# A change to a kernel

A Trainium2 kernel in raw Bass. Each change is traced through the code before it is run; then its result is given, and at the end why.

## The inputs

From the reference program:

~~~python
D_MODEL = 1024
BATCH = 1
SEQ = 512
DEPTH = 1
MEM_LEN = 256
A_HEADS = 8
A_HEAD_DIM = 64
A_WIDTH = A_HEADS * A_HEAD_DIM
MOBA_BLOCK = 256
MOBA_TOPK = 3
Q_BLOCK = 128
G_HEADS = 4
G_WIDTH = D_MODEL - A_WIDTH
G_HEAD_V = G_WIDTH // G_HEADS
G_KEY_WIDTH = G_WIDTH // 2
G_HEAD_K = G_KEY_WIDTH // G_HEADS
G_GATE_RANK = 16
G_GATE_NORM = 16.0
G_CHUNK = 64
MIX_WIDTH = A_WIDTH + G_WIDTH
IN_SPLITS = (A_WIDTH, A_WIDTH, A_WIDTH, G_KEY_WIDTH, G_KEY_WIDTH, G_WIDTH, G_GATE_RANK, G_WIDTH)
IN_COLS = 3 * A_WIDTH + 2 * G_KEY_WIDTH + G_WIDTH + G_GATE_RANK + G_WIDTH
X_HEADS = 4
X_HEAD_DIM = D_MODEL // X_HEADS
D_FF = 4 * D_MODEL
RP_BUCKETS = 32
RP_MAX_DIST = 128
EPS = 1e-6
GMLP_WIDTH = 512
GMLP_GROUPS = 4
GMLP_GROUP_DIM = GMLP_WIDTH // GMLP_GROUPS
CHUNK = 128
ATTN_PATTERNS = ((128, 1), (512, 4), (2048, 16))
N_ATTN_GROUPS = len(ATTN_PATTERNS)
HEADS_PER_GROUP = 4
HEAD_DIM = 128
ATTN_GROUP_WIDTH = HEADS_PER_GROUP * HEAD_DIM
ROPE_DIM = HEAD_DIM // 4
def setup_inputs(seed=0):
    out = dict(first_inputs(seed))
    for name, value in second_inputs(seed + 1).items():
        if name != "x":
            out[name + "_2"] = value
    return out
def setup_inputs(seed=0):
    import zlib
    import numpy as np
    out = dict(_drawn_inputs(seed))
    spreads = {}
    factors = {'norm_xattn': 8.0,
     'norm_mem': 6.001,
     'b_gate_2': 8.0,
     'ln_v_bias_2': 5.854,
     'norm_mlp': 3.855}
    for name, (base, spread) in spreads.items():
        noise = np.random.default_rng([zlib.crc32(name.encode()), seed]).standard_normal(out[name].shape)
        drawn = base * np.exp(spread * noise) if base else spread * noise
        out[name] = __import__('jax').numpy.asarray(drawn.astype(out[name].dtype))
    for name, factor in factors.items():
        out[name] = (out[name] * factor).astype(out[name].dtype)
    return out
~~~

## The kernel

This version passes the check below. Parts that the changes do not touch are left out, as marked.

~~~python
import math
from contextlib import ExitStack
from itertools import chain
import numpy as np
import concourse.bass as bass
from concourse import mybir
F32 = mybir.dt.float32
F32R = mybir.dt.float32r
I32 = mybir.dt.int32
ACT = mybir.ActivationFunctionType
ALU = mybir.AluOpType
AX = mybir.AxisListType
P = 128
T = 512
TT = T // P
D = 1024
KC = D // P
M = 256
MT = M // P
A_HEADS, A_DIM = 8, 64
G_HEADS, G_DK, G_DV, G_RANK = 4, 64, 128, 16
G_NORM = 16.0
X_HEADS, X_DIM = 4, 256
FF = 4096
CHUNKS = FF // T
B_HEADS, B_DIM = 4, 128
PATTERNS = 3
RADIUS = 64
ROPE_DIM = 32
ROPE_THETA = 500000.0
EPS = 1e-6
MASKED = -1e30
RP_BUCKETS, RP_MAX_DIST = 32, 128
LEVELS = (64, 32, 16, 8, 4, 2, 1)
WORDS = 1024
NEAR = 2 * P
REL = 3 * P
COLS = {}
# ... lines 39 to 44 left out
NCOLS = _at
W_IN = dict(qa=0, ka=512, va=1024, glaqk=1536, vg=2048, glr=2560, rg=2576)
def mlp_order():
    return ([("up", 0)] + [x for c in range(0, CHUNKS - 2, 2)
                           for x in (("up", c + 1), ("down", c), ("up", c + 2), ("down", c + 1))]
            + [("up", CHUNKS - 1), ("down", CHUNKS - 2), ("down", CHUNKS - 1)])
# ... lines 51 to 68 left out
GROUPS = stream_groups()
TILES = 4 * len(GROUPS)
RAW = 2
# ... lines 72 to 78 left out
        self.out, self.major, self.src, self.dst = out, major, src, dst
        self.rows, self.half, self.bank, self.blk, self.mid = rows, half, bank, blk, mid
        self.first, self.splits, self.tile, self.slots_free = first, splits, tile, slots_free
        self.ready, self.qk_ready, self.after = ready, qk_ready, after
        self.tiles, self.gains, self.chunks, self.row, self.row_n = tiles, gains, chunks, row, row_n
        self.of = of
        self.roped, self.packed, self.rstd, self.xn, self.hi, self.xrows, self.smax, self.merged, self.relu = (
            roped, packed, rstd, xn, hi, xrows, smax, merged, relu)
class Schedule:
    def __init__(self):
        self.items, self.body, self.open = [], None, []
        self.fills, self.counts = [0] * 8, {}
        self.group = 0
        self.last_bank = None
    def fill(self, bank):
        c = [self.fills[bank], 0]
        self.fills[bank] += 1
        if self.body is not None:
            self.open.append((c, ("bank", bank)))
        return c
    def fills_of(self, bank):
        c = [self.fills[bank], 0]
        if self.body is not None:
            self.open.append((c, ("bank", bank)))
        return c
    def count(self, name, n):
        c = [self.counts.get(name, 0), 0]
        self.counts[name] = c[0] + n
        if self.body is not None:
            self.open.append((c, ("count", name)))
        return c
    def add(self, kind, banks=(), counts=(), **more):
        fields = dict(more)
        for name, n in dict(counts).items():
            fields[name] = self.count(name, n)
        st = Step(kind, list(banks), [self.fill(b) for b in banks], **fields)
        (self.items if self.body is None else self.body).append(st)
        return st
    def begin_loop(self, turns):
        self.turns, self.body, self.open = turns, [], []
        self.before = (list(self.fills), dict(self.counts), self.group)
    def end_loop(self):
        fills, counts, group = self.before
# ... lines 122 to 134 left out
    def gemm(self, *args, **more):
        for _ in self.bank_steps(*args, **more):
            pass
    def bank_steps(self, out, major, src, rows=KC, banks=4, halves=1, ready=None, blk=0, mid=None, dst=None, p=None,
             after=None):
# ... lines 140 to 160 left out
def at(count, turn, plus=0):
    value, growth = count
    if turn is None or growth == 0:
        return value + plus
    assert value + plus > 0
    return turn * growth + (value + plus)
SIDE = (4, 5, 6, 7)
CAUSAL = [(i, k) for i in range(TT) for k in range(i + 1)]
BAND = [(i, k) for i in range(TT) for k in range(max(0, i - 1), min(TT, i + 2))]
OWN = [(i, i) for i in range(TT)]
ROW_PLACES = [(3, 0, 0, True), (2, 1, 0, False), (0, 1, 3 * P, True), (1, 2, 0, True)]
BAND_PLACES = [(1, 0, 0, True), (2, 1, 0, True), (0, 2, 0, False), (3, 2, 2 * P, True)]
PAIRS = [(j, i) for i in range(TT) for j in range(i)]
def make_schedule():
    s = Schedule()
    s.applied = [None] * TT
    def go(steps, n):
        for _ in range(n):
            next(steps, None)
    def scale_rms(src, tt, at_):
        if at_ == "evac":
            at_ = ready()
        return s.add("scale_rms", src=src, n=tt, ready=at_, after=s.applied[tt] if at_ == "rows" else None)
    def scale_by(src, tt):
        st = s.add("scale", counts={"rstd": 1, "xn": 1}, src=src, n=tt)
        if tt == 0:
            s.scaled = st.xn
    def scale(src, tt, at_):
        scale_rms(src, tt, at_)
        scale_by(src, tt)
    def transposed(tiles, gains, dst, src):
        chunks = [4, 5, 6, 7, 0, 1, 2, 3] if src == "mix" else list(range(KC))
        st = s.add("turn", range(KC), {"hi": KC}, tiles=tiles, gains=gains, dst=dst, src=src, chunks=chunks,
                   ready=all_out() if src == "mix" else None)
        return [(chunks.index(c), st.fill[chunks.index(c)], 1) for c in range(KC)]
    def norm(gain, dst, tiles=TT):
        return transposed(tiles, [gain] * KC, dst, s.scaled)
    def rows_rms(name, src, tt):
        s.add("rows_rms", ready=ready(), row=name, src=src, n=tt)
    def rows_by(name, src, tt, row_n):
        st = s.add("rows", counts={"rstd": 1, "xrows": 1}, row=name, src=src, n=tt, row_n=row_n)
        s.applied[tt] = st.xrows
    def tile_by_tile(steps, work):
        for tt in range(TT):
            go(steps, 1)
            work(tt)
    def ready():
        return [(b, s.fills_of(b), 0) for b in range(4)]
    def all_out():
        return [(b, s.fills_of(b), 0) for b in range(8)]
    def filled_by(st):
        return [(b, f, 1) for b, f in zip(st.banks, st.fill)]
    def run_mlp(dst, act_ready, work):
        def up(act_ready, c):
            s.gemm("up", "T", "act", ready=act_ready, mid=c % 2)
        def down(mid_ready, c):
            s.gemm("add", "tok", "mid", rows=4, halves=2, ready=mid_ready, mid=c % 2, dst=dst)
# ... lines 218 to 230 left out
        steps = s.bank_steps("add", "tok", "mid", rows=4, halves=2, ready=odd, mid=1, dst=dst)
        go(steps, TT)
        tile_by_tile(steps, work)
    for tt in range(TT):
# ... lines 235 to 241 left out
    go(steps, 4)
    qk_ready = ready()
    s.glr = s.add("glr", (4,))
    s.add("gate", (5, 6), qk_ready=qk_ready)
    s.gemm("vg", "tok", "act")
    near_ready = filled_by(s.add("flip", SIDE))
    steps = chain(s.bank_steps("rg", "tok", "act"), s.bank_steps("qa", "T", "act"), s.bank_steps("ka", "T", "act"),
                  s.bank_steps("va", "tok", "act"))
    last = len(LEVELS)
    s.levels = {last: s.add("level", SIDE, n=last, qk_ready=qk_ready)}
    for n in range(last):
        go(steps, 1 if n == 0 else 2)
        s.levels[n] = s.add("level", SIDE[n % 2 * 2:n % 2 * 2 + 2], n=n, ready=all_out())
        if n == 0:
            s.add("farprep")
        if n == last - 2:
            s.add("farmid")
    go(steps, 1)
    s.add("far", [SIDE[n % 4] for n in range(len(PAIRS))])
    go(steps, 1)
    s.add("glaout", SIDE)
    go(steps, 16)
    act_free = ready()
    qk = [s.add("sa_qk", (4, 5, 6), {"smax": 4}, h=0, ready=near_ready + act_free),
          s.add("sa_qk", (0, 1, 2), {"smax": 4}, h=1)]
    t = [s.add("sa_t", qk[h].banks, h=h, ready=filled_by(qk[h])) for h in range(2)]
    for tt in range(MT):
        scale("mem", tt, "mem")
    for h in range(2):
        s.add("sa_pv", ((7, 3)[h],), h=h, ready=filled_by(t[h]))
    mem_ready = norm("norm_mem", "memT", MT)
    steps = chain(s.bank_steps("kx", "T", "memT", ready=mem_ready, blk=0), s.bank_steps("kx", "T", "memT", blk=1),
                  s.bank_steps("vx", "tok", "memT", banks=2, blk=0), s.bank_steps("vx", "tok", "memT", banks=2, blk=1))
    for h in range(2, A_HEADS):
        qk = s.add("sa_qk", (4, 5, 6), {"smax": 4}, h=h)
        go(steps, 1)
        t = s.add("sa_t", (4, 5, 6), h=h, ready=filled_by(qk))
        go(steps, 1)
        s.add("sa_pv", (7,), h=h, ready=filled_by(t))
    go(steps, 16)
    s.add("reload", ready=ready())
    mix_ready = transposed(TT, [None] * 4 + ["g_norm"] * 4, "mid", "mix")
    s.gemm("add", "tok", "mid", ready=mix_ready, dst="x", blk=0, after="x_back")
    tile_by_tile(s.bank_steps("add", "tok", "mid", dst="x", blk=1), lambda tt: scale("x", tt, "evac"))
    act_ready = norm("norm_xattn", "act")
    s.gemm("qx", "T", "act", ready=act_ready, blk=0)
    half_done = ready()
    steps = s.bank_steps("qx", "T", "act", blk=1)
    s.add("ca_qk", (4, 5), {"smax": 1}, h=0, ready=half_done)
    go(steps, 1)
    t = [s.add("ca_t", (6, 7), h=0)]
    go(steps, 1)
    pv = [s.add("ca_pv", (4, 5), {"hi": 2}, h=0, ready=filled_by(t[0]))]
    s.add("ca_qk", (6, 7), {"smax": 1}, h=1)
    go(steps, 1)
    t.append(s.add("ca_t", (4, 5), h=1))
    s.add("ca_qk", (6, 7), {"smax": 1}, h=2, ready=ready()[0:2])
    go(steps, 1)
    s.add("ca_qk", (2, 3), {"smax": 1}, h=3, ready=ready()[2:4])
    t.append(s.add("ca_t", (0, 1), h=2))
    pv.append(s.add("ca_pv", (4, 5), {"hi": 2}, h=1, ready=filled_by(t[1])))
    pv.append(s.add("ca_pv", (6, 7), {"hi": 2}, h=2, ready=filled_by(t[2])))
    t.append(s.add("ca_t", (0, 1), h=3))
    pv.append(s.add("ca_pv", (4, 5), {"hi": 2}, h=3, ready=filled_by(t[3])))
    ox_ready = [r for st in pv for r in filled_by(st)]
    s.add("load2", ready=all_out())
    s.gemm("add", "tok", "mid", ready=ox_ready, dst="x", blk=0)
    tile_by_tile(s.bank_steps("add", "tok", "mid", dst="x", blk=1), lambda tt: scale("x", tt, "evac"))
    act_ready = norm("norm_mlp", "act")
    def block_end(tt):
        if tt < TT:
            rows_rms("norm_final", "x", tt)
        if tt >= 1:
            rows_by("norm_final", "x", tt - 1, 1)
        if tt >= 2:
            scale_by("x", tt - 2)
        if tt >= 1:
            scale_rms("x", tt - 1, "rows")
        if tt == TT:
            scale_by("x", TT - 1)
# ... lines 322 to 325 left out
    def project(p, ready=None):
        for dst in ("q", "k"):
            yield from s.bank_steps("rope", "T", "act", ready=ready if dst == "q" else None, dst=dst, p=p, after=roped[0])
            roped[0] = s.add("rope", counts={"roped": 1, "packed": 0}, dst=dst, p=p).roped
    go(project(0, act_ready), 16)
    for p in range(PATTERNS):
        s.gemm("v2", "tok", "act", p=p)
        v_ready, mine = ready(), roped[0]
        qk_banks = lambda h: (4, 5, 6) if p == 0 else (4 + h % 2,)
        t_banks = (4, 5, 6) if p == 0 else (6,)
        steps = project(p + 1) if p + 1 < PATTERNS else s.bank_steps("v", "tok", "act")
        qk = s.add("bt_qk", qk_banks(0), {"smax": 1}, h=0, p=p, roped=mine)
        for h in range(B_HEADS):
            go(steps, 1)
            t = s.add("bt_t", t_banks, h=h, p=p, ready=filled_by(qk))
            early = p > 0 and h + 1 < B_HEADS
            if early:
                qk = s.add("bt_qk", qk_banks(h + 1), {"smax": 1}, h=h + 1, p=p, roped=mine)
            if p + 1 < PATTERNS:
                go(steps, 1)
            s.add("bt_pv", (7,), h=h, p=p, ready=filled_by(t) + (v_ready if h == 0 else []))
            if not early and h + 1 < B_HEADS:
                qk = s.add("bt_qk", qk_banks(h + 1), {"smax": 1}, h=h + 1, p=p, roped=mine)
        go(steps, 16)
        s.add("stats", p=p, ready=all_out())
# ... lines 351 to 353 left out
    s.add("joint", ready=attended)
    s.add("lnv", counts={"rstd": 1}, ready=v_done, row_n=3)
    go(steps, 16)
    ya = s.add("spatial", SIDE)
# ... lines 358 to 361 left out
    for g in range(4):
        go(steps, 1)
        s.add("ya", counts={"hi": 1, "merged": 1}, n=g, of=ya)
    go(steps, 4)
    s.add("ybsplit", counts={"hi": 1}, ready=filled_by(ya))
    for n in range(2, 4):
        s.gemm("gate", "T", "act", blk=n)
# ... lines 369 to 372 left out
    def mixed(tt):
        if tt < TT:
            rows_rms("norm_mix_post_2", "y", tt)
            rows_by("norm_mix_post_2", "y", tt, 4)
        if tt >= 1:
            scale_rms("x", tt - 1, "rows")
            scale_by("x", tt - 1)
# ... lines 380 to 383 left out
    def end(tt):
        if tt < TT:
            rows_rms("norm_mlp_post_2", "y", tt)
        if tt >= 1:
            rows_by("norm_mlp_post_2", "y", tt - 1, 5)
# ... lines 389 to 391 left out
def two_blocks(nc, a, out):
    s = make_schedule()
    with ExitStack() as ctx:
        def sem(name):
            return ctx.enter_context(nc.semaphore(name))
        slab_bytes = 212800
        base = -(-nc.sbuf_base // 64) * 64
        ctx.enter_context(nc.sbuf_tensor("slab", [P, slab_bytes], mybir.dt.uint8, align_bytes=64))
        top = [0]
        KB = 1024
# ... lines 402 to 406 left out
        assert top[0] <= slab_bytes, top[0]
        def place(name, where, shape, dtype=F32, skip=0):
            return nc.alloc_sbuf_tensor_at(name, [P] + shape, dtype, offset=base + region[where] + skip)
        x = place("x_tok", "x", [TT, D])
        w_raw = place("w_raw", "raw", [RAW, WORDS])
# ... lines 412 to 420 left out
        def const(name, shape, dtype=F32, rows=P):
            n = int(np.prod(shape)) * 4
            t = nc.alloc_sbuf_tensor_at(name, [rows] + shape, dtype, offset=base + region["const"] + cat[0])
            cat[0] += -(-n // 32) * 32
            assert cat[0] <= 23 * KB, (name, cat[0])
            return t
        ident = const("ident", [P])
        cols = const("cols", [NCOLS])
        row = const("row", [D])
        eps = const("eps", [1])
        sumsq = const("sumsq", [16])
# ... lines 432 to 437 left out
        near = const("near", [A_HEADS, NEAR])
        bucket = place("bucket", "const", [REL], skip=cat[0] - 8 * KB)
        table = place("table", "const", [A_HEADS], skip=cat[0] - 4 * KB)
        bias_row = place("bias_row", "const", [REL], skip=cat[0] - 10 * KB)
        mirror = const("mirror", [P])
        nmax = const("nmax", [A_HEADS, TT])
# ... lines 444 to 451 left out
        pack = const("pack", [T])
        ya_sum = place("ya_sum", "const", [2, T], skip=cat[0] - 2 * KB)
        turned = const("turned", [T])
        mden = const("mden", [PATTERNS, TT, B_HEADS, 2])
# ... lines 456 to 462 left out
        vmean = const("vmean", [TT, 2])
        ws_t = place("ws_t", "const", [4, P], skip=cat[0])
        bs_row = place("bs_row", "const", [4, P], skip=cat[0] + 2 * KB)
        assert cat[0] + 4 * KB <= 23 * KB
        mem = place("mem_tok", "v", [MT, D])
# ... lines 468 to 472 left out
        qk_g = place("qk_g", "mid", [4, T])
        vg = place("vg", "mid", [TT, 4 * P], skip=8 * KB)
        sg = place("sg", "mid", [TT, 4 * P], skip=16 * KB)
        va = place("va", "mid", [TT, 4 * P], skip=24 * KB)
        g_hi = place("g_hi", "mid", [KC, P], F32R, 16 * KB)
        g_lo = place("g_lo", "mid", [KC, P], F32R, 20 * KB)
        g_raw = place("g_raw", "mid", [KC, G_RANK], skip=24 * KB)
        og = place("og", "mid", [TT, 4 * P])
        qa = place("qa", "y", [4, T])
        ka = place("ka", "y", [4, T], skip=8 * KB)
        cum = place("cum", "x", [2, T])
        ex_g = place("ex_g", "x", [2, T], skip=4 * KB)
        lev = [place(f"lev{n}", "x", [2, T], skip=(8 + 4 * n) * KB) for n in range(2)]
        near_back = place("near_back", "u", [A_HEADS, NEAR])
        a_own = place("a_own", "v", [2, TT, 2, P])
        a_far = place("a_far", "x", [2, len(PAIRS), 2, P], skip=4 * KB)
        q_far = place("q_far", "u", [2, T])
        k_far = place("k_far", "u", [2, T], skip=4 * KB)
        q_mid = place("q_mid", "x", [2, 3, P])
        square_g = nc.alloc_sbuf_tensor_at("square_g", [P, 2, T], F32, offset=base + region["const"] + phase)
        n_causal = len(CAUSAL) * P
        p_a = [place(f"p_a{n}", "act", [n_causal], skip=n * 4 * n_causal) for n in range(2)]
        pt_a = [place(f"pt_a{n}", "act", [n_causal], skip=(2 + n) * 4 * n_causal) for n in range(2)]
        o_a = place("o_a", "act", [TT, 4 * P], skip=24 * KB)
        qx = place("qx", "y", [KC, T])
        spot = lambda h: ("mid", 16 + 4 * h) if h < 2 else ("act", 4 * (h - 2))
        p_x = [place(f"p_x{h}", spot(n)[0], [TT, M], skip=spot(n)[1] * KB) for h, n in enumerate((0, 1, 0, 3))]
        pt_x = [place(f"pt_x{h}", spot(h)[0], [MT, T], skip=(spot(h)[1] + 8) * KB) for h in range(X_HEADS)]
        relu = [place(f"relu{n}", "v", [T], skip=2 * n * KB) for n in range(2)]
        square = [place(f"square{n}", "v", [T], skip=(4 + 2 * n) * KB) for n in range(2)]
        slot = lambda name, n, shape, skip=0: place(name, *(("y", shape, F32, 8 * KB * n + skip) if n < 2 else
                                                           ("uv"[n - 2], shape, F32, skip) if n < 4 else
                                                           ("mid", shape, F32, 8 * KB * (n - 4) + skip)))
        qk_b = {"q": [slot(f"q_b{p}", (6, 1, 6)[p], [B_HEADS, T]) for p in range(PATTERNS)],
                "k": [slot(f"k_b{p}", (7, 2, 7)[p], [B_HEADS, T]) for p in range(PATTERNS)]}
        n_band, n_own = len(BAND) * P, len(OWN) * P
        p_band = [slot(f"p_band{n}", 4, [n_band], n * 4 * n_band) for n in range(2)]
        p_own = [slot(f"p_own{n}", 4, [n_own], n * 4 * n_own) for n in range(2)]
        p_b = lambda st: (p_band if st.p == 0 else p_own)[st.h % 2]
        pt_band, pt_own = slot("pt_band", 4, [n_band], 8 * n_band), slot("pt_own", 4, [n_own], 8 * n_own)
        pt_b = lambda st: pt_band if st.p == 0 else pt_own
        v_b = slot("v_b", 3, [TT, 4 * P])
        u_b = [slot(f"u_b{p}", (0, 5, 1)[p], [B_HEADS, T]) for p in range(PATTERNS)]
# ... lines 516 to 519 left out
        squares = {"norm_final": y, "norm_mix_post_2": place("squares_mid", "mid", [TT, D]),
                   "norm_mlp_post_2": place("squares_act", "act", [TT, D])}
        psum = ctx.enter_context(nc.psum_tensor("banks", [P, 8, 512], F32))
        bias_dram = nc.dram_tensor("bias_dram", [A_HEADS, REL], F32).ap()
        stat_dram = nc.dram_tensor("stat_dram", [PATTERNS, T, B_HEADS * 2], F32).ap()
        share_dram = nc.dram_tensor("share_dram", [PATTERNS, T * B_HEADS], F32).ap()
# ... lines 526 to 535 left out
        xn_made = sem("xn_made")
        x_rows = sem("x_rows")
        x_in = [sem(f"x_in{tt}") for tt in range(TT)]
        mem_in, cols_in, const_in, glr_in, table_in = (sem(n) for n in ("mem_in", "cols_in", "const_in", "glr_in", "table_in"))
# ... lines 540 to 543 left out
        sig_made = sem("sig_made")
        smax = sem("smax")
        px_made = sem("px_made")
        bias_out, near_in = sem("bias_out"), sem("near_in")
# ... lines 548 to 564 left out
        def wait(eng, s_, value):
            if not isinstance(value, int) or value > 0:
                eng.wait_ge(s_, value)
        def landed(t):
            return w_first[:, t, :] if t < 4 else w_raw[:, t % RAW, :]
        def wait_ready(eng, ready, turn):
            for b, count, plus in ready:
                wait(eng, bank_free[b], at(count, turn, plus))
        def walk(eng, handle):
            for item in s.items:
                if isinstance(item, tuple):
                    turns, body = item
                    with eng.Fori(0, turns) as turn:
                        for st in body:
                            handle(st, turn)
                else:
                    handle(item, None)
        def col(name, n=0, rows=P):
            return cols[0:rows, COLS[name] + n:COLS[name] + n + 1]
        def per_pattern(ap, p):
            return ap if p == 0 else ap.rearrange("q (r m) -> q m r", r=4)
        def natural(ap, p):
            return ap if p == 0 else ap.rearrange("q (m r) -> q m r", r=4)
        def over(ap, n):
            return ap.unsqueeze(1).broadcast_to([ap.shape[0], n, ap.shape[1]])
        def each(ap, n):
            return ap.unsqueeze(2).broadcast_to([ap.shape[0], ap.shape[1], n])
# ... lines 592 to 615 left out
        def blocks_of(p):
            return BAND if p == 0 else OWN
        block = ctx.enter_context(nc.Block())
        @block.sync
        def _(sp):
# ... lines 621 to 634 left out
            for tt in range(TT):
                sp.wait_ge(x_rows, s.counts["xrows"] - TT + tt + 1)
                sp.dma_start(out[P * tt:P * tt + P, :], x[:, tt, :]).then_inc(stored, 16)
            sp.wait_ge(stored, 16 * TT)
        def split_waits(eng, st, turn):
            if st.slots_free is not None:
                b, count = st.slots_free
                wait(eng, bank_done[b], at(count, turn))
        @block.tensor
        def _(pe):
            def product(out_ap, lhs, rhs, start, stop):
                pe.matmul(out_ap, lhs[0], rhs[0], start=start, stop=False)
                pe.matmul(out_ap, lhs[0], rhs[1], start=False, stop=False)
                return pe.matmul(out_ap, lhs[1], rhs[0], start=False, stop=stop)
            def begin(bank, count, turn):
                wait(pe, bank_free[bank], at(count, turn))
# ... lines 651 to 681 left out
            def handle(st, turn):
# ... lines 683 to 774 left out
                elif k == "glaout":
                    for i in range(TT):
                        b = SIDE[i]
                        if i == 0:
                            for n in range(4):
                                begin(SIDE[n], st.fill[n], turn)
                        for h in range(G_HEADS):
                            for j in range(i + 1):
                                lhs = a_own[:, h % 2, i, h // 2, :] if j == i else a_far[:, h % 2, PAIRS.index((j, i)), h // 2, :]
                                mm = pe.matmul(psum[:, b, h * P:h * P + P], lhs, vg[:, j, h * P:h * P + P],
                                               start=(j == 0), stop=(j == i))
                        mm.then_inc(bank_done[b], 1)
                elif k == "sa_qk":
                    rows, pair = slice(64 * (st.h % 2), 64 * (st.h % 2) + 64), st.h // 2
                    for i, n, c0, ends in ROW_PLACES:
                        b = st.banks[n]
                        if c0 == 0:
                            begin(b, st.fill[n], turn)
                        mm = pe.matmul(psum[:, b, c0:c0 + P * (i + 1)], qa[rows, pair, i * P:i * P + P],
                                       ka[rows, pair, 0:P * (i + 1)], start=True, stop=True)
                        if ends:
                            mm.then_inc(bank_done[b], 1)
                elif k in ("sa_t", "bt_t"):
                    blocks = CAUSAL if k == "sa_t" else blocks_of(st.p)
                    src = p_a[st.h % 2] if k == "sa_t" else p_b(st)
                    wait_ready(pe, st.ready, turn)
                    for n in range(len(blocks)):
                        b = st.banks[n // 4]
                        if n % 4 == 0:
                            begin(b, st.fill[n // 4], turn)
                        mm = pe.transpose(psum[:, b, n % 4 * P:n % 4 * P + P], src[:, n * P:n * P + P], ident[:])
                        if n % 4 == 3 or n == len(blocks) - 1:
                            mm.then_inc(bank_done[b], 1)
                elif k == "sa_pv":
                    b = st.banks[0]
                    begin(b, st.fill[0], turn)
                    wait_ready(pe, st.ready, turn)
                    for i in range(TT):
                        for j in range(i + 1):
                            n = CAUSAL.index((i, j))
                            mm = pe.matmul(psum[:, b, i * A_DIM:i * A_DIM + A_DIM], pt_a[st.h % 2][:, n * P:n * P + P],
                                           va[:, j, st.h * A_DIM:st.h * A_DIM + A_DIM], start=(j == 0), stop=(j == i))
                    mm.then_inc(bank_done[b], 1)
                elif k == "ca_qk":
                    if st.ready is not None:
                        wait_ready(pe, st.ready, turn)
# ... lines 821 to 846 left out
                elif k == "bt_qk":
                    pe.wait_ge(roped, at(st.roped, turn, 1))
                    q_b, k_b = qk_b["q"][st.p], qk_b["k"][st.p]
                    if st.p == 0:
                        for i, n, c0, ends in BAND_PLACES:
                            b = st.banks[n]
                            if c0 == 0:
                                begin(b, st.fill[n], turn)
                            ks = [kt for q_, kt in BAND if q_ == i]
                            mm = pe.matmul(psum[:, b, c0:c0 + P * len(ks)], q_b[:, st.h, i * P:i * P + P],
                                           k_b[:, st.h, ks[0] * P:(ks[-1] + 1) * P], start=True, stop=True)
                            if ends:
# ... lines 859 to 889 left out
        def _(act):
            step = [0]
            def then(ins):
                step[0] += 1
                ins.then_inc(act_step, 1)
                act.wait_ge(act_step, step[0])
            def split(st, turn):
                for tile in st.splits:
                    split_waits(act, st, turn)
                    one_split(tile, turn)
            def one_split(tile, turn):
                t = tile[0]
                if t < 4:
                    act.wait_ge(first_in[t], 16)
                else:
                    act.wait_ge(raw_in[t % RAW], at([16 * ((t - 4) // RAW + 1), tile[1] * 16 // RAW], turn))
                act.activation(w_hi[:, t % 8, :], landed(t), ACT.Copy).then_inc(hi_w, 1)
            def tables():
                act.preload_act_table_set("natural_log_exp_and_others")
            def rms(slot, width, signal):
                then(act.activation(lnv[:, slot], sumsq[:, slot], ACT.Ln, bias=eps[:, 0:1], scale=1.0 / width))
                act.activation(rstd[:, slot], lnv[:, slot], ACT.Exp, scale=-0.5).then_inc(signal, 1)
            def gemm(st, turn):
                split(st, turn)
                b = st.bank
                filled = lambda: wait(act, bank_done[b], at(st.fill[0], turn, 1))
                plain = copies_of(st)
                if plain is not None and plain[3]:
# ... lines 918 to 943 left out
                elif st.out == "gate":
                    filled()
                    if st.blk == 1 and b == 0:
                        act.wait_ge(yb_sum, 1)
                    if st.blk == 3 and b == 0:
                        act.wait_ge(yb_split, 1)
                    act.activation(gate[st.blk][:, b, :], psum[:, b, :], ACT.Sigmoid,
                                   bias=col("b_gate_2", 4 * st.blk + b)).then_inc(bank_free[b], 1)
                    if st.blk == 3 and b == TT - 1:
                        tables()
                elif st.out == "merge":
                    act.wait_ge(merged, at(st.merged, turn, 1))
                    act.activation(act_hi[:, 4 * st.half + b, :], gate[st.half][:, b, :], ACT.Copy).then_inc(hi_made, 1)
            def handle(st, turn):
# ... lines 958 to 967 left out
                elif k in ("scale_rms", "rows_rms"):
# ... lines 969 to 971 left out
                    else:
                        waste = squares[st.row]
                    tt = st.n
                    if st.ready == "mem":
# ... lines 976 to 978 left out
                    elif st.ready == "rows":
                        act.wait_ge(x_rows, at(st.after, turn, 1))
                    else:
                        wait_ready(act, st.ready[tt:tt + 1], turn)
# ... lines 983 to 993 left out
                elif k == "gate":
# ... lines 995 to 998 left out
                    act.wait_ge(gate_abs, 2)
                    then(act.activation(ex_g[:], ex_g[:], ACT.Exp, scale=-1.0))
                    act.activation(ex_g[:], ex_g[:], ACT.Ln, bias=1.0).then_inc(gate_log, 1)
                    for n in range(2):
                        act.wait_ge(lev_diff, 2 * n + 2)
                        act.activation(ex_g[:], ex_g[:], ACT.Exp, scale=1.0 / G_NORM).then_inc(lev_exp, 1)
                elif k == "flip":
                    for n in range(0, 4, 2):
# ... lines 1007 to 1009 left out
                elif k == "level":
                    n = st.n + 2
                    if n < len(LEVELS):
                        act.wait_ge(lev_diff, 2 * n + 2)
                        act.activation(ex_g[:], ex_g[:], ACT.Exp, scale=1.0 / G_NORM).then_inc(lev_exp, 1)
                elif k == "farprep":
                    act.wait_ge(cum_made, 2)
                    then(act.activation(q_far[:], cum[:], ACT.Exp, scale=1.0 / G_NORM))
                    last = cum[:].rearrange("q c (t n) -> q c t n", t=TT)[:, :, :, P - 1]
                    then(act.activation(decay[:], last, ACT.Exp, scale=1.0 / G_NORM))
                    act.wait_ge(far_diff, TT * 2)
                    act.activation(k_far[:], k_far[:], ACT.Exp, scale=1.0 / G_NORM).then_inc(far_exp, 1)
                elif k == "far":
                    for n in range(0, len(PAIRS), 2):
                        b = SIDE[n % 4]
                        act.wait_ge(bank_done[b], at(st.fill[n], turn, 1))
                        act.activation(a_far[:, n % 2, n - n % 2:n - n % 2 + 2].rearrange("q t c i -> q (t c i)"), psum[:, b, :], ACT.Copy).then_inc(bank_free[b], 1)
                elif k == "glaout":
                    for i in range(TT):
                        act.wait_ge(bank_done[SIDE[i]], at(st.fill[i], turn, 1))
                        wait(act, ss_g, i - 1)
                        act.activation(square_g[:, i % 2, :], psum[:, SIDE[i], :], ACT.Square).then_inc(sq_g, 1)
                        act.wait_ge(ss_g, i + 1)
                        rms(slice(4 * i, 4 * i + 4), G_DV, rstd_g)
                elif k == "sa_qk":
                    for order, (i, b_n, c0, ends) in enumerate(ROW_PLACES):
                        act.wait_ge(smax, at(st.smax, turn, order + 1 if ends else order + 2))
                        n, b = CAUSAL.index((i, 0)), st.banks[b_n]
                        ins = act.activation(p_a[st.h % 2][:, n * P:(n + i + 1) * P], psum[:, b, c0:c0 + P * (i + 1)], ACT.Exp,
                                             bias=nmax[:, st.h, i:i + 1], accum_out=den[:, st.h, i:i + 1])
                        if ends:
                            ins.then_inc(bank_free[b], 1)
                elif k in ("sa_t", "bt_t"):
                    dst = pt_a[st.h % 2] if k == "sa_t" else pt_b(st)
                    n = len(CAUSAL if k == "sa_t" else blocks_of(st.p))
                    for part in range(0, (n + 3) // 4, 2):
                        w, b = min(4, n - 4 * part) * P, st.banks[part]
                        act.wait_ge(bank_done[b], at(st.fill[part], turn, 1))
                        act.activation(dst[:, 4 * part * P:4 * part * P + w], psum[:, b, 0:w], ACT.Copy).then_inc(bank_free[b], 1)
                elif k == "ca_qk":
                    act.wait_ge(smax, at(st.smax, turn, 1))
                    for tt in range(TT):
                        b = st.banks[tt // 2]
                        ins = act.activation(p_x[st.h][:, tt, :], psum[:, b, tt % 2 * M:tt % 2 * M + M], ACT.Exp,
                                             bias=nmax[:, st.h, tt:tt + 1], accum_out=den[:, st.h, tt:tt + 1])
                        if tt % 2:
                            ins.then_inc(bank_free[b], 1)
                elif k == "ca_t":
                    b = st.banks[0]
                    act.wait_ge(bank_done[b], at(st.fill[0], turn, 1))
# ... lines 1060 to 1065 left out
                elif k == "bt_qk":
                    blocks = blocks_of(st.p)
                    act.wait_ge(smax, at(st.smax, turn, 1))
                    places = BAND_PLACES if st.p == 0 else [(i, 0, i * P, i == TT - 1) for i in range(TT)]
                    for i, b_n, c0, ends in places:
                        ks = [n for n, (q_, _) in enumerate(blocks) if q_ == i]
                        w, b = len(ks) * P, st.banks[b_n]
                        ins = act.activation(p_b(st)[:, ks[0] * P:ks[0] * P + w], psum[:, b, c0:c0 + w], ACT.Exp,
                                             bias=nbias[:, st.h, i:i + 1], scale=B_DIM ** -0.5,
                                             accum_out=mden[:, st.p, i, st.h, 1:2])
# ... lines 1076 to 1081 left out
                elif k == "joint":
                    act.wait_ge(joint_diff, 1)
                    act.activation(ex[:], ex[:], ACT.Exp, scale=B_DIM ** -0.5).then_inc(joint_exp, 1)
                elif k == "lnv":
                    tables()
                    act.wait_ge(vn_stats, 1)
                    then(act.activation(lnv[:, 0:TT], vmean[:, :, 1], ACT.Ln, bias=eps[:, 0:1]))
                    act.activation(rstd[:, 0:TT], lnv[:, 0:TT], ACT.Exp, scale=-0.5).then_inc(rstd_made, 1)
                elif k == "ya":
                    act.wait_ge(merged, at(st.merged, turn, 1))
# ... lines 1092 to 1100 left out
        def _(dve):
            step = [0]
            def then(ins):
                step[0] += 1
                ins.then_inc(dve_step, 1)
                dve.wait_ge(dve_step, step[0])
            def one_split(tile, turn):
                t = tile[0]
                dve.wait_ge(hi_w, at(tile, turn, 1))
                dve.tensor_tensor(w_lo[:, t % 8, :], landed(t), w_hi[:, t % 8, :], ALU.subtract).then_inc(lo_w, 1)
            def split(st, turn):
                for tile in st.splits:
                    split_waits(dve, st, turn)
                    one_split(tile, turn)
            def gemm(st, turn):
                split(st, turn)
                b = st.bank
                filled = lambda: wait(dve, bank_done[b], at(st.fill[0], turn, 1))
                plain = copies_of(st)
                if plain is not None and not plain[3]:
                    filled()
                    dve.tensor_scalar(plain[0], plain[1], plain[2], None, ALU.mult).then_inc(bank_free[b], 1)
# ... lines 1123 to 1150 left out
                    ga, gb = gate[st.half][:, b, :], gate[2 + st.half][:, b, :]
                    then(dve.tensor_tensor(gb, psum[:, b, :], gb, ALU.mult))
                    dve.tensor_tensor(ga, ga, gb, ALU.add).then_inc(merged, 1)
            def handle(st, turn):
                k = st.kind
                if k == "start":
                    for t in (2 * st.n, 2 * st.n + 1):
                        one_split([t, 0], None)
                elif k == "gemm":
                    gemm(st, turn)
                elif k == "scale":
                    src, dst = (mem, memn) if st.src == "mem" else (x, y)
                    tt = st.n
                    dve.wait_ge(rstd_made, at(st.rstd, turn, 1))
                    dve.tensor_scalar(dst[:, tt, :], src[:, tt, :], rstd[:, tt:tt + 1], None, ALU.mult).then_inc(xn_made, 1)
                elif k == "rows":
                    dve.wait_ge(row_in, 16 * st.row_n)
                    src = {"x": x, "y": y}[st.src]
                    tt = st.n
                    dve.wait_ge(rstd_made, at(st.rstd, turn, 1))
                    ins = dve.scalar_tensor_tensor(src[:, tt, :], src[:, tt, :], rstd[:, tt:tt + 1], row[:], ALU.mult, ALU.mult)
                    if st.row == "norm_mlp_post_2":
                        ins.then_inc(y_made, 1)
                    elif st.src == "y":
                        then(ins)
                        dve.tensor_tensor(x[:, tt, :], x[:, tt, :], y[:, tt, :], ALU.add).then_inc(x_rows, 1)
                    else:
                        ins.then_inc(x_rows, 1)
                elif k == "turn":
                    for n_c, c in enumerate(st.chunks):
                        b, n = n_c, P * st.tiles
                        dve.wait_ge(hi_made, at(st.hi, turn, n_c + 1))
                        if st.dst == "mid":
                            hi, lo = mid_hi[c // 4][:, c % 4, :], mid_lo[c // 4][:, c % 4, :]
                        else:
                            hi, lo = [t_[:, c, :] for t_ in {"act": (act_hi, act_lo), "memT": (mem_hi, mem_lo)}[st.dst]]
                        gain = st.gains[c]
                        scale = 1.0 if gain is None else col(gain, 0 if gain == "g_norm" else c)
                        dve.scalar_tensor_tensor(lo, psum[:, b, 0:n], scale, hi, ALU.mult, ALU.subtract).then_inc(bank_free[b], 1)
                elif k == "glr":
                    dve.wait_ge(bank_done[4], at(st.fill[0], turn, 1))
                    dve.wait_ge(bias_out, 16)
                    dve.tensor_copy(glr_t[:], psum[0:G_RANK, 4, :]).then_inc(bank_free[4], 1)
                elif k == "gate":
                    for pair in range(2):
                        dve.wait_ge(gate_abs, pair + 1)
                        ins = dve.tensor_scalar(lev[0][:, pair, :], psum[:, 5 + pair, :], col("b_gate", pair), 0.0, ALU.add, ALU.min)
# ... lines 1198 to 1219 left out
                elif k == "level":
                    dve.wait_ge(own_clear, 1)
                    dve.wait_ge(const_in, 32)
                    if st.n < len(LEVELS):
                        size = LEVELS[st.n]
                        halves = lambda ap: ap.rearrange("q n (b s l) -> q n b s l", s=2, l=size)[:, :, :, 1, :]
                        wait_ready(dve, st.ready[4:], turn)
                        for kind in range(2):
# ... lines 1228 to 1265 left out
                elif k == "glaout":
                    for i in range(TT):
# ... lines 1268 to 1274 left out
                        dve.tensor_tensor(og[:, i, :], og[:, i, :], sg[:, i, :], ALU.mult).then_inc(bank_free[SIDE[i]], 1)
                elif k == "sa_qk":
                    if st.h == 0:
                        wait_ready(dve, st.ready, turn)
                    for i, b_n, c0, ends in ROW_PLACES:
                        b, end = st.banks[b_n], c0 + P * (i + 1)
                        dve.wait_ge(bank_done[b], at(st.fill[b_n], turn, 1))
                        n = min(P * (i + 1), NEAR)
                        then(dve.tensor_tensor(psum[:, b, end - n:end], psum[:, b, end - n:end], near[:, st.h, NEAR - n:NEAR], ALU.add))
                        dve.tensor_reduce(nmax[:, st.h, i:i + 1], psum[:, b, c0:end], AX.X, ALU.max, negate=True).then_inc(smax, 1)
                elif k in ("sa_t", "bt_t"):
                    dst = pt_a[st.h % 2] if k == "sa_t" else pt_b(st)
# ... lines 1287 to 1297 left out
                elif k == "ca_qk":
# ... lines 1299 to 1301 left out
                    dve.tensor_reduce(nmax[:, st.h, :], psum[:, b:b + 2, :].rearrange("q b (t m) -> q (b t) m", t=2), AX.X, ALU.max,
                                      negate=True).then_inc(smax, 1)
                    for n in range(2):
                        dve.wait_ge(bank_free[st.banks[n]], at(st.fill[n], turn, 1))
# ... lines 1306 to 1330 left out
                elif k == "bt_qk":
# ... lines 1332 to 1346 left out
                    then(ins)
                    dve.tensor_scalar(nbias[:, st.h, :], mden[:, st.p, :, st.h, 0], B_DIM ** -0.5, None, ALU.mult).then_inc(smax, 1)
                elif k == "joint":
                    dve.wait_ge(nat_in, 16)
# ... lines 1351 to 1374 left out
                elif k == "lnv":
# ... lines 1376 to 1384 left out
                    for tt in range(TT):
                        then(dve.tensor_scalar(vt[:, tt, :], vt[:, tt, :], vmean[:, tt, 0:1], rstd[:, tt:tt + 1], ALU.subtract, ALU.mult))
                        then(dve.tensor_tensor(vt[:, tt, :], vt[:, tt, :], row[:, 0:512], ALU.mult))
                        dve.tensor_tensor(vt[:, tt, :], vt[:, tt, :], row[:, 512:1024], ALU.add).then_inc(vn_made, 1)
                elif k == "ya":
                    g, b = st.n, SIDE[st.n]
# ... lines 1391 to 1408 left out
        def _(pool):
# ... lines 1410 to 1415 left out
            def load_row(parts):
                for name, c0, n in parts:
                    pool.dma_start(row[:, c0:c0 + n], a[name].partition_broadcast(P)).then_inc(row_in, 16)
            pool.dma_start(table[0:RP_BUCKETS, :], a["table"]).then_inc(table_in, 16)
            pool.dma_start(bucket[0:RP_BUCKETS, :], a["bucket"]).then_inc(table_in, 16)
            load_row([("norm_final", 0, D)])
            pool.memset(a_own[:], 0.0).then_inc(own_clear, 1)
            def handle(st, turn):
# ... lines 1424 to 1437 left out
                    pool.dma_start(bias_dram, bias_row[0:A_HEADS, :]).then_inc(bias_out, 16)
                    pool.wait_ge(bias_out, 16)
                    toeplitz = bass.AP(tensor=bias_dram.tensor, offset=0, ap=[[1, P], [REL, A_HEADS], [1, NEAR]])
                    pool.dma_start(near_back[:], toeplitz).then_inc(near_in, 16)
                elif k == "level":
                    if st.n + 2 < len(LEVELS):
                        level(st.n + 2, st)
                elif k == "glaout":
                    wait_ready(pool, [(b, st.fill[n], 1) for n, b in enumerate(SIDE)], turn)
                    pool.dma_start(mem[:], a["mem"].rearrange("(t p) d -> p t d", p=P)).then_inc(mem_in, 16)
                elif k == "reload":
                    wait_ready(pool, st.ready, turn)
                    pool.dma_start(x[:], a["x"].rearrange("(t p) d -> p t d", p=P)).then_inc(x_back, 16)
                elif k == "load2":
                    wait_ready(pool, st.ready, turn)
                    pool.dma_start(cosine[:], a["cosine"]).then_inc(b2_in, 16)
                    pool.dma_start(sine[:], a["sine"]).then_inc(b2_in, 16)
                    pool.dma_start(band[:], a["band"]).then_inc(b2_in, 16)
                    pool.dma_start(own[:], a["own"]).then_inc(b2_in, 16)
                    pool.dma_start(ws_t[:], a["w_spatial_t"]).then_inc(ws_in, 16)
                    pool.dma_start(bs_row[:].rearrange("q g t -> q (g t)"), a["b_spatial_2"].partition_broadcast(P)).then_inc(ws_in, 16)
                elif k == "rows" and st.row == "norm_mlp_post_2":
                    pool.wait_ge(y_made, st.n + 1)
                    pool.tensor_tensor(x[:, st.n, :], x[:, st.n, :], y[:, st.n, :], ALU.add).then_inc(x_rows, 1)
                elif k == "rows" and st.n == TT - 1:
                    pool.wait_ge(x_rows, at(st.xrows, turn, 1))
                    if st.row == "norm_final":
                        load_row([("ln_v_gain_2", 0, 512), ("ln_v_bias_2", 512, 512)])
                    elif st.row == "norm_mix_post_2":
                        load_row([("norm_mlp_post_2", 0, D)])
                elif k == "spatial":
                    pool.wait_ge(vn_made, TT)
                    load_row([("norm_mix_post_2", 0, D)])
                elif k == "ybsum":
                    pool.wait_ge(wide_in[0], 16)
                    wait_ready(pool, st.ready, turn)
                    pool.tensor_tensor(u_b[0][:], u_b[0][:], wide[0][:].rearrange("q t h -> q h t"), ALU.mult).then_inc(yb_first, 1)
                elif k == "stats":
                    wait_ready(pool, st.ready, turn)
                    src, dst = mden[:, st.p].rearrange("q t h s -> q t (h s)"), stat_dram[st.p]
                    if st.p == 0:
                        pool.dma_start(dst.rearrange("(t q) v -> q t v", t=TT), src).then_inc(stat_out, 16)
                    else:
# ... lines 1481 to 1490 left out
            def level(n, st):
                size = LEVELS[n]
                view = lambda ap: ap.rearrange("q c (b s l) -> q (c b) s l", s=2, l=size)
                c_, e_, l_ = view(cum[:]), view(ex_g[:]), view(lev[n % 2][:])
                q_, k_ = view(qk_g[:, 0:2, :]), view(qk_g[:, 2:4, :])
# ... lines 1496 to 1510 left out
def rel_bucket(d):
    exact = RP_BUCKETS // 2
    large = exact + (np.log(np.maximum(d, 1).astype(np.float32) / np.float32(exact))
                     / np.float32(math.log(RP_MAX_DIST / exact)) * np.float32(RP_BUCKETS - exact)).astype(np.int32)
    return np.where(d < exact, np.maximum(d, 0), np.minimum(large, RP_BUCKETS - 1))
def shape_constants():
# ... lines 1517 to 1528 left out
    return {
# ... lines 1530 to 1533 left out
        "cosine": np.tile(np.concatenate([cos, cos]), (B_HEADS, 1)).astype(np.float32),
        "sine": np.tile(np.concatenate([-sin, sin]), (B_HEADS, 1)).astype(np.float32),
# ... lines 1536 to 1538 left out
def lay_out(inputs):
# ... lines 1540 to 1542 left out
    tiles = []
    for name, r0, rows, c0, n in GROUPS:
        w = inputs[name][0][r0:r0 + rows, c0:c0 + n]
        if n == 512:
            w = w.reshape(4, 2, P, 512).transpose(0, 2, 1, 3)
        else:
            w = w.reshape(2, 2, P, 2, 512).transpose(3, 0, 2, 1, 4)
        tiles.append(w.reshape(4, P, WORDS))
    a["weights"] = np.concatenate(tiles)
    a["cols"] = np.concatenate([inputs[n].reshape(-1, P) for n in COLS]).T.copy()
# ... lines 1553 to 1556 left out
    a["b_spatial_2"] = inputs["b_spatial_2"].reshape(-1)
    for n in ("norm_final", "ln_v_gain_2", "ln_v_bias_2", "norm_mix_post_2", "norm_mlp_post_2"):
        a[n] = inputs[n].reshape(-1)
    return {n: np.ascontiguousarray(v) for n, v in a.items()}
def kernel(**inputs):
    import concourse.bacc as bacc
    from concourse.bass_utils import run_bass_kernel_spmd
    nc = bacc.Bacc("TRN2", target_bir_lowering=False, num_devices=1)
    arrays = lay_out({n: np.asarray(v) for n, v in inputs.items()})
    aps = {n: nc.dram_tensor(f"in_{n}", v.shape, mybir.dt.from_np(v.dtype), kind="ExternalInput").ap()
           for n, v in arrays.items()}
    out = nc.dram_tensor("out", (T, D), F32, kind="ExternalOutput").ap()
    two_blocks(nc, aps, out)
    r = run_bass_kernel_spmd(nc, [{f"in_{n}": v for n, v in arrays.items()}], core_ids=[0])
    return r.results[0]["out"].reshape(1, T, D)
~~~

## The check

Each version is built for the chip and then run in the instruction-level simulator with its race detector on. The run must end, and the outputs must be finite and agree with the reference within bounds. A version can fail by a data race, a semaphore race, a deadlock, NaN or inf, wrong values, a read of memory that it has not written, or a refusal by the build. The simulator fills memory that was never written with NaN and refuses most reads of bytes that still belong to an earlier tile.

## Change 1, to the kernel above

~~~diff
--- before.py
+++ after.py
@@ -260,10 +260,9 @@
     s.add("far", [SIDE[n % 4] for n in range(len(PAIRS))])
     go(steps, 1)
     s.add("glaout", SIDE)
+    qk = [s.add("sa_qk", (0, 1, 2), {"smax": 4}, h=0, ready=near_ready + ready())]
     go(steps, 16)
-    act_free = ready()
-    qk = [s.add("sa_qk", (4, 5, 6), {"smax": 4}, h=0, ready=near_ready + act_free),
-          s.add("sa_qk", (0, 1, 2), {"smax": 4}, h=1)]
+    qk.append(s.add("sa_qk", (4, 5, 6), {"smax": 4}, h=1))
     t = [s.add("sa_t", qk[h].banks, h=h, ready=filled_by(qk[h])) for h in range(2)]
     for tt in range(MT):
         scale("mem", tt, "mem")
@@ -491,7 +490,9 @@
         q_mid = place("q_mid", "x", [2, 3, P])
         square_g = nc.alloc_sbuf_tensor_at("square_g", [P, 2, T], F32, offset=base + region["const"] + phase)
         n_causal = len(CAUSAL) * P
-        p_a = [place(f"p_a{n}", "act", [n_causal], skip=n * 4 * n_causal) for n in range(2)]
+        p_even, p_odd = (place(f"p_a{n}", "act", [n_causal], skip=n * 4 * n_causal) for n in range(2))
+        p_first = place("p_first", "x", [n_causal])
+        p_a = lambda h: p_first if h == 0 else (p_even, p_odd)[h % 2]
         pt_a = [place(f"pt_a{n}", "act", [n_causal], skip=(2 + n) * 4 * n_causal) for n in range(2)]
         o_a = place("o_a", "act", [TT, 4 * P], skip=24 * KB)
         qx = place("qx", "y", [KC, T])
@@ -796,7 +797,7 @@
                             mm.then_inc(bank_done[b], 1)
                 elif k in ("sa_t", "bt_t"):
                     blocks = CAUSAL if k == "sa_t" else blocks_of(st.p)
-                    src = p_a[st.h % 2] if k == "sa_t" else p_b(st)
+                    src = p_a(st.h) if k == "sa_t" else p_b(st)
                     wait_ready(pe, st.ready, turn)
                     for n in range(len(blocks)):
                         b = st.banks[n // 4]
@@ -1035,7 +1036,7 @@
                     for order, (i, b_n, c0, ends) in enumerate(ROW_PLACES):
                         act.wait_ge(smax, at(st.smax, turn, order + 1 if ends else order + 2))
                         n, b = CAUSAL.index((i, 0)), st.banks[b_n]
-                        ins = act.activation(p_a[st.h % 2][:, n * P:(n + i + 1) * P], psum[:, b, c0:c0 + P * (i + 1)], ACT.Exp,
+                        ins = act.activation(p_a(st.h)[:, n * P:(n + i + 1) * P], psum[:, b, c0:c0 + P * (i + 1)], ACT.Exp,
                                              bias=nmax[:, st.h, i:i + 1], accum_out=den[:, st.h, i:i + 1])
                         if ends:
                             ins.then_inc(bank_free[b], 1)
@@ -1169,7 +1170,7 @@
                     tt = st.n
                     dve.wait_ge(rstd_made, at(st.rstd, turn, 1))
                     ins = dve.scalar_tensor_tensor(src[:, tt, :], src[:, tt, :], rstd[:, tt:tt + 1], row[:], ALU.mult, ALU.mult)
-                    if st.row == "norm_mlp_post_2":
+                    if st.row == "norm_mlp_post_2" and tt < TT - 1:
                         ins.then_inc(y_made, 1)
                     elif st.src == "y":
                         then(ins)
@@ -1456,6 +1457,8 @@
                     pool.dma_start(own[:], a["own"]).then_inc(b2_in, 16)
                     pool.dma_start(ws_t[:], a["w_spatial_t"]).then_inc(ws_in, 16)
                     pool.dma_start(bs_row[:].rearrange("q g t -> q (g t)"), a["b_spatial_2"].partition_broadcast(P)).then_inc(ws_in, 16)
+                elif k == "rows" and st.row == "norm_mlp_post_2" and st.n == TT - 1:
+                    pass
                 elif k == "rows" and st.row == "norm_mlp_post_2":
                     pool.wait_ge(y_made, st.n + 1)
                     pool.tensor_tensor(x[:, st.n, :], x[:, st.n, :], y[:, st.n, :], ALU.add).then_inc(x_rows, 1)
~~~

### Trace

1. The hunks, in order.
- Hunk 1, `make_schedule`: `sa_qk` h=0 moves ahead of the trailing `go(steps, 16)`, onto banks 0, 1, 2. h=1 goes to banks 4, 5, 6. `act_free` is replaced by an earlier `ready()`.
- Hunk 2: new `p_first` in region "x" at byte 0, and `p_a` becomes a function of the head.
- Hunks 3 and 4: PE `sa_t` and ACT `sa_qk` call `p_a(st.h)`.
- Hunk 5, DVE "rows": for `norm_mlp_post_2`, tile 3 no longer takes the `y_made` branch.
- Hunk 6, Pool: "rows" of that norm with n=3 does nothing.

2. Is the input of head 0 complete at the new place? The chain is rg, qa, ka, va, apparently 4 steps each (the body of `bank_steps` is left out). `go` takes 1, then 2 for each of n=1..6, giving 13, then 1 before "far" and 1 before "glaout": 15. Only the va step of bank 3 remains. Head 0 reads `qa[rows, 0, ...]` and `ka[rows, 0, ...]`, pair 0. PE has already passed `begin` for va banks 0 to 2, which waits for their ka fills to be freed, and `begin` of `sa_qk` waits for the va fills of those banks. With the usual bank-per-pair layout of a "T" product, pair 0 is bank 0. For pairs 1 to 3, va bank 3 still precedes the later heads on PE, so ka bank 3 is awaited there.

3. Does the new order deadlock? On PE the order is glaout, sa_qk h=0, va bank 3, sa_qk h=1. ACT and DVE walk the same items. DVE for h=0 waits on `near_ready` and on bank_free at the counts before va bank 3, all of which earlier items produce. `ready()` is evaluated before `add` counts the new fills, so it does not wait on itself. `smax` is counted h=0 then h=1, and DVE increments in that order: 4 for h=0, then 4 for h=1. No cycle appears.

4. Does `p_first` hit live bytes? `n_causal` is 10*128 = 1280 floats, 5120 bytes. Region "x" holds `cum` at 0 to 4 KiB, `q_mid` at 0 to 3 KiB, and `a_far` from 4 KiB (2*6*2*128*4 = 12288 bytes). So `p_first` covers `q_mid`, the remains of `cum` and 1 KiB of `a_far`. The last readers of `a_far` are PE matmuls of glaout. ACT writes `p_first` only after its own glaout branch ran `act.wait_ge(bank_done[SIDE[i]], at(st.fill[i], turn, 1))` for all four i, and the Trainium skill's TensorE page states that matmuls start and end in program order. `q_mid` appears to belong to the far products, earlier on PE. The level and farprep lines that read `cum` are partly left out; the printed ACT waits on `lev_diff` and `far_diff` precede this point.

5. Who overwrites `p_first` later? "reload" on Pool writes x after `wait_ready(pool, st.ready, turn)` on banks 0 to 3, whose fills come after `sa_t` h=0 on PE. The left-out placement of `memn` could be in "x", yet its DVE write follows DVE's part of `sa_t` for both heads, and PE finishes h=0 before h=1's transposes. That closes the buffer against these two writes.

6. With `act_free` gone, what keeps head 1's write of `p_odd` (region "act") off the operand that va bank 3 still reads? ACT waits on `smax`, DVE increments it after `bank_done[b]` of h=1, and PE increments that after va bank 3's matmuls. `pt_a` is written after transposes that come later still. Ordered.

7. Does `sa_pv` h=0 see `va` tile 3? The copy of bank 3 is on ACT or DVE (`copies_of` is left out). `ready=filled_by(t[h])` waits for banks 0, 1, 2 to be freed. ACT frees parts 0 and 2 in the printed lines, and part 1 is left to the other engine, presumably DVE. Each comes after va bank 3's copy in its strict FIFO queue. The same dependence is used where `ends` is false. Head 1 uses bank 3 and also waits in `begin`.

8. Are the new operands legal? `p_first` is fp32 in SBUF, written by an ACT activation from PSUM and read by a PE transpose, as `p_a` was. Uses of `p_a` in unseen lines cannot be checked.

9. Now the tail, DVE tile by tile. `rows_by("norm_mlp_post_2", "y", tt - 1, 5)` has src "y". For n=0, 1, 2 the branch is `ins.then_inc(y_made, 1)`. For n=3 the condition is false, so `elif st.src == "y"` runs: `then(ins)`, then `x[:, 3, :]` plus `y[:, 3, :]` with `.then_inc(x_rows, 1)`. The self-wait in `then` covers the read of y. The data of tile 3 is right.

10. Pool: for n=0, 1, 2 it waits `y_made` at 1, 2, 3, adds and increments `x_rows`; for n=3, `pass`. The `pass` also keeps n=3 out of the `st.n == TT - 1` branch, so no `load_row` is triggered. The total on `x_rows` remains four, so the last wait can be met.

11. What do the four waits mean? Let B be `s.counts["xrows"] - TT`. Sync runs `sp.wait_ge(x_rows, s.counts["xrows"] - TT + tt + 1)` and stores `x[:, tt, :]`: B+1 for tile 0, B+2 for tile 1, B+3 for tile 2, B+4 for tile 3. Before the change Pool made all four increments in its queue order, so B+3 meant tiles 0 to 2. Now three come from Pool and one from DVE.

12. Is DVE's increment held behind Pool's third? On DVE, tile 3 waits for `row_in`, `rstd_made` and its own `dve_step`; no printed line waits on Pool or on `x_rows`. ACT's rms for tile 3 depends on y's last bank, not on Pool's add. Pool can therefore still be in tile 2's add, or earlier, when DVE finishes tile 3.

13. The bad run: Pool has incremented for tiles 0 and 1, value B+2. DVE finishes tile 3, value B+3. Sync's wait for tile 2 passes and its DMA reads `x[:, 2, :]` while Pool is adding into it. Even B+1 can be met by DVE instead of Pool's tile 0. The engines run independently and meet only through semaphores, as the Trainium skill's architecture page states. Pool's two-input add is about twice as slow as VectorE's, so the window is not merely theoretical.

14. Is the mix of two engines on `x_rows` new in kind? DVE raised it earlier for `norm_final` and `norm_mix_post_2`, but Pool's tail increments wait on `y_made`, which DVE raises after those. Only the final DVE increment lacks such an edge.

15. Weighing: the moved attention head and `p_first` close on `bank_done`, `smax` and queue order. The tail leaves `x_rows` with unordered increments from Pool and DVE, and sync's waits for tiles 0 to 2 can be met by different ones. A detector of orderings should object whatever the timing; the stale store of tile 2 is its consequence. The forecast is failure by a semaphore race on `x_rows`, with a data race on `x` as the nearest alternative.

Verdict before the run: it fails with a semaphore race (chance of passing: 5 in 100).

### Result

The version failed with a semaphore race.

~~~text
SemaphoreRace: DVE (I-10960) increments semaphore 129:x_rows from 11 to 12 and is not ordered after SP (I-213)'s wait for it >= 9, which can be met by Pool (I-11135) (incremented it to 9) and also by this update: on hardware the wait may pass after either.
~~~

## Trying a fix

Trace step 12 found it: DVE's tile 3 increment of x_rows, 11 to 12, waits on no Pool add, so SP's wait for 9, meant for Pool's tile 0, can count it. DVE must first wait for 11, Pool's third increment; `at(st.xrows, turn)` gives that.

~~~diff
--- before.py
+++ after.py
@@ -1175,4 +1175,6 @@
                     elif st.src == "y":
                         then(ins)
+                        if st.row == "norm_mlp_post_2":
+                            dve.wait_ge(x_rows, at(st.xrows, turn))
                         dve.tensor_tensor(x[:, tt, :], x[:, tt, :], y[:, tt, :], ALU.add).then_inc(x_rows, 1)
                     else:
~~~

The added wait orders DVE's increment to 12 after Pool's to 9, 10 and 11, so it can meet none of SP's waits for tiles 0 to 2. Pool's adds need only `y_made` at 1 to 3, which DVE raised earlier, so no cycle forms. The count before tile 3 is 8 + 3 = 11. The remaining risk is a fault hidden in the moved head 0 or in `p_first`, whose overlaps rest partly on left-out lines. Chance of passing: 89 in 100.

The patched version passed the check.

The run confirms that a wait for 11 before DVE's add clears the race, and shows no second fault; the patched version was not run on a chip. It cures the fault and gives up the overlap of DVE's tile 3 add with Pool's adds. "DVE must first wait for 11" is too strong: a semaphore of its own for tile 3, awaited by sync before that tile's store, would also do.

## Why change 1 failed

Where all increments of the semaphore are 1, as on `x_rows` here, an increment that a wait for at least a count did not count is safe only when ordered after that wait or after the increments it counted. This rule of the race detector decides the case. Before the change Pool's queue supplied it, making all four tail increments in order. A chip could be harmed too: the Trainium skill's architecture page has engines meeting only through semaphores, so sync could store a tile that Pool has not yet added (not run).

The trace in hindsight. Steps 11 to 13 decided it, with B = 8. Step 13's stale store of tile 2 was not run.

Step 10 credits the `pass` with "so no `load_row` is triggered"; for `norm_mlp_post_2` the `st.n == TT - 1` branch loads nothing, and the older `elif` would have caught the step first. What the `pass` prevents is Pool's wait for `y_made` at 4, which no increment would now meet.

Steps 2, 4, 5 and 7 lean on left-out lines (`bank_steps`, the `memn` placement, DVE's `sa_t`). The patched version keeps the moved head and `p_first` and passes, which settles those doubts in the simulator only.

To carry over. When one of several increments of a counted semaphore, each of 1, moves to another engine, check each intermediate wait value: if the moved increment stays on that semaphore, it must be ordered, for each wait that is not meant to count it, after that wait or after the increments that the wait counts. Otherwise it can meet the wait in place of one of them.
